# A change to a kernel

A Trainium2 kernel in raw Bass. Each change is traced through the code before it is run; then its result is given, and at the end why.

## The inputs

From the reference program:

~~~python
D_MODEL = 1024
BATCH = 1
SEQ = 1024
DEPTH = 2
DEC_BATCH = 1
DEC_SEQ = 512
PAST_LEN = 128
GRID_W = 64
Q_BLOCK = 128
EPS = 1e-6
ROPE_THETA = 10000.0
NEG_INF = -1e30
A_HEADS = 8
A_HEAD_DIM = 64
DILATED_CONFIGS = ((128, 1), (512, 4), (2048, 16))
MLA_HEADS = 8
MLA_Q_RANK = 256
MLA_KV_RANK = 128
MLA_NOPE_DIM = 64
MLA_ROPE_DIM = 32
MLA_V_DIM = 64
C_HEADS = 16
C_KV_HEADS = 4
C_HEAD_DIM = 64
A_WIDTH = A_HEADS * A_HEAD_DIM
B_WIDTH = MLA_HEADS * MLA_V_DIM
AB_WIDTH = A_WIDTH + B_WIDTH
SPLIT_AB = list(np.cumsum([A_WIDTH, A_WIDTH, A_WIDTH, MLA_Q_RANK, MLA_KV_RANK, MLA_ROPE_DIM]))
IN_AB = 3 * A_WIDTH + MLA_Q_RANK + MLA_KV_RANK + MLA_ROPE_DIM + AB_WIDTH
C_WIDTH = C_HEADS * C_HEAD_DIM
C_KV_WIDTH = C_KV_HEADS * C_HEAD_DIM
SPLIT_C = list(np.cumsum([C_WIDTH, C_KV_WIDTH, C_KV_WIDTH]))
IN_C = C_WIDTH + 2 * C_KV_WIDTH + C_WIDTH
N_EVEN_LAYERS = (DEPTH + 1) // 2
N_ODD_LAYERS = DEPTH // 2
kernel_name = "hybrid_dilated_mla_axial_gqa_encoder"
def setup_inputs(seed: int = 0) -> dict:
    key = jax.random.key(seed)
    ks = jax.random.split(key, 16)
    def w(k, shape, fan_in):
        return jax.random.normal(k, shape, jnp.float32) * (fan_in ** -0.5)
    def gain(k, shape):
        return 1.0 + 0.05 * jax.random.normal(k, shape, jnp.float32)
    return {
        "x_prompt": jax.random.normal(ks[0], (BATCH, SEQ, D_MODEL), jnp.float32),
        "x_sample": jax.random.normal(ks[1], (DEC_BATCH, DEC_SEQ, D_MODEL), jnp.float32),
        "norm_pre": gain(ks[2], (DEPTH, D_MODEL)),
        "norm_post": gain(ks[3], (DEPTH, D_MODEL)),
        "w_in_ab": w(ks[4], (N_EVEN_LAYERS, D_MODEL, IN_AB), D_MODEL),
        "mla_q_norm": gain(ks[5], (N_EVEN_LAYERS, MLA_Q_RANK)),
        "w_uq": w(ks[6], (N_EVEN_LAYERS, MLA_Q_RANK, MLA_HEADS * (MLA_NOPE_DIM + MLA_ROPE_DIM)), MLA_Q_RANK),
        "mla_kv_norm": gain(ks[7], (N_EVEN_LAYERS, MLA_KV_RANK)),
        "w_ukv": w(ks[8], (N_EVEN_LAYERS, MLA_KV_RANK, MLA_HEADS * (MLA_NOPE_DIM + MLA_V_DIM)), MLA_KV_RANK),
        "w_out_ab": w(ks[9], (N_EVEN_LAYERS, AB_WIDTH, D_MODEL), AB_WIDTH),
        "w_in_c": w(ks[10], (N_ODD_LAYERS, D_MODEL, IN_C), D_MODEL),
        "c_q_norm": gain(ks[11], (N_ODD_LAYERS, C_HEAD_DIM)),
        "c_k_norm": gain(ks[12], (N_ODD_LAYERS, C_HEAD_DIM)),
        "w_out_c": w(ks[13], (N_ODD_LAYERS, C_WIDTH, D_MODEL), C_WIDTH),
    }
def setup_inputs(seed=0):
    import zlib
    import numpy as np
    out = dict(_drawn_inputs(seed))
    spreads = {}
    factors = {'mla_q_norm': 3.33}
    for name, (base, spread) in spreads.items():
        noise = np.random.default_rng([zlib.crc32(name.encode()), seed]).standard_normal(out[name].shape)
        drawn = base * np.exp(spread * noise) if base else spread * noise
        out[name] = __import__('jax').numpy.asarray(drawn.astype(out[name].dtype))
    for name, factor in factors.items():
        out[name] = (out[name] * factor).astype(out[name].dtype)
    return out
~~~

## The kernel

This version passes the check below. Parts that the changes do not touch are left out, as marked.

~~~python
from contextlib import ExitStack
import concourse.bass as bass
from concourse import mybir
F32 = mybir.dt.float32
F32R = mybir.dt.float32r
ALU = mybir.AluOpType
ACT = mybir.ActivationFunctionType
AX_X = mybir.AxisListType.X
P = 128
D = 1024
KT = D // P
SEQ, DEC = 1024, 512
T = SEQ + DEC
CH = 512
NC = T // CH
TT = T // P
EPS = 1e-6
HD = 64
ROPE = 32
BW = 1920
AUG = 8
SWAP16 = [(i + 16) % 32 for i in range(32)]
def ds(start, size):
    return bass.ds(start, size)
def wait_count(eng, sem, value):
    if isinstance(value, int) and value <= 0:
        return
    eng.wait_ge(sem, value)
# ... lines 29 to 38 left out
class Arena:
    def __init__(self, nc):
        self.nc, self.sems = nc, []
    def sem(self, name):
        self.sems.append(self.nc.alloc_semaphore(name=name))
        return self.sems[-1]
# ... lines 45 to 48 left out
    def scope(self):
        return Scope(self.nc)
class Scope(ExitStack):
# ... lines 52 to 54 left out
    def sb(self, name, shape, dtype=F32):
        return self.enter_context(self.nc.sbuf_tensor(name, shape, dtype))
    def both(self, name, shape):
        offset = (self.nc.sbuf_base + 31) // 32 * 32
        plain = self.sb(name, shape)
        return plain, self.nc.alloc_sbuf_tensor_at(f"{name}_r", shape, F32R, offset=offset)
    def banks(self, name, count):
        return self.enter_context(self.nc.psum_tensor(name, [P, count * CH], F32))
def project(nc, ar, tag, x, rstd, tiles, gain, groups, values, consts, src=None, tabs=None):
    XH, XF, XL = x
    ones, epst, arrays = consts
    x_in = [ar.sem(f"{tag}_x_in{c}") for c in range(NC)]
    x_sq, x_sum, x_sd, x_rstd, x_h, x_hi = (ar.sem(f"{tag}_x_{n}") for n in ("sq", "sum", "sd", "rstd", "h", "hi"))
    x_lo_v, x_lo_p = ar.sem(f"{tag}_x_lo_v"), ar.sem(f"{tag}_x_lo_p")
    NT = sum(g[2] for g in groups)
    raw_in = [ar.sem(f"{tag}_w_in{i}") for i in range(2)]
    w_scaled, w_hi, w_ready = ar.sem(f"{tag}_w_scaled"), ar.sem(f"{tag}_w_hi"), ar.sem(f"{tag}_w_ready")
    acc_ready = ar.sem(f"{tag}_acc_ready")
    acc_read = {g[1]: ar.sem(f"{tag}_acc_read{g[1]}") for g in groups}
    acc_read[NT] = ar.sem(f"{tag}_acc_read_v")
    v_used = ar.sem(f"{tag}_v_used")
    hi_ready = ar.sem(f"{tag}_hi_ready")
    stored = [ar.sem(f"{tag}_stored{i}") for i in range(3)]
    g_exp, g_one, g_rcp = ar.sem(f"{tag}_g_exp"), ar.sem(f"{tag}_g_one"), ar.sem(f"{tag}_g_rcp")
    has_qk = any(g[0] == "qk" for g in groups)
    if has_qk:
        q_raw, q_sum, q_sd, q_rstd = (ar.sem(f"{tag}_q_{x}") for x in ("raw", "sum", "sd", "rstd"))
        q_sw, q_cos, q_sin, q_rot, q_done, q_lo, q_seen = (
            ar.sem(f"{tag}_q_{x}") for x in ("sw", "cos", "sin", "rot", "done", "lo", "seen"))
    hi0, qk0, nh, nq = {}, {}, 0, 0
    for kind, t0, nt, _ in groups:
        hi0[t0], qk0[t0] = nh, nq
# ... lines 87 to 92 stand in the diff
        wg = sc.sb(f"{tag}_wg", [P, D])
        wh = [sc.sb(f"{tag}_wh{i}", [P, D], F32R) for i in range(2)]
        wl = [sc.sb(f"{tag}_wl{i}", [P, D], F32R) for i in range(2)]
        sh, sl, ta, tb = ([sc.sb(f"{tag}_{n}{i}", [P, CH]) for i in range(3)] for n in ("sh", "sl", "ta", "tb"))
        if src is not None:
# ... lines 98 to 109 left out
        bank = [acc[:, i * CH:(i + 1) * CH] for i in range(6)]
        sums = [ssb[:, i * CH:(i + 1) * CH] for i in range(2)]
        block = sc.enter_context(nc.Block())
        def cols(c):
            return slice(c * CH, (c + 1) * CH)
# ... lines 115 to 121 left out
        def _(sp):
# ... lines 123 to 137 left out
            for kind, t0, nt, opt in groups:
                final = t0 + nt == NT
                def pair(i, first, last):
                    for b in range(2):
                        tl = i * 2 + b
# ... lines 143 to 149 stand in the diff
                            else:
                                sp.wait_ge(acc_read[t0], tl * 3 + (c + 1))
# ... lines 152 to 158 stand in the diff
            nhd = values["heads"]
            def store_half(half):
                for i in range(6 * half, 6 * half + 6):
                    sp.wait_ge(acc_read[NT], i + 1)
                    for part, stage in (("hi", sh), ("lo", sl)):
                        sp.dma_start(values[part].rearrange("h p i d -> p h i d")[:, :, i, :],
                                     stage[i % 3][:, 0:nhd * HD].rearrange("p (h d) -> p h d", d=HD)
                                     ).then_inc(stored[i % 3], 16)
            for u in range(VU):
                b = (NT + u) % 2
                sp.wait_ge(w_ready, NT + u - 1)
                sp.dma_start(raw[b][:, 0:W], values["w"][u % (VU // 2)]).then_inc(raw_in[b], 16)
                if u == VU // 2 + 1:
# ... lines 172 to 178 stand in the diff
                def v(x):
                    return x[:, 0:w].rearrange("p (k n) -> p k n", k=g.shape[1])
                gb = g.unsqueeze(2).to_broadcast([P, g.shape[1], w // g.shape[1]])
                pool.wait_ge(raw_in[b], counts[1])
                wait_count(pool, free_sem, counts[0])
                nc.gpsimd.tensor_tensor(v(wh[b]), v(raw[b]), gb, ALU.mult).then_inc(w_hi, 1)
                wait_count(pool, w_ready, t)
                nc.gpsimd.tensor_tensor(v(wg), v(raw[b]), gb, ALU.mult).then_inc(w_scaled, 1)
# ... lines 187 to 191 left out
            lo = x_split(pool, x_lo_p, nc.gpsimd, 1)
# ... lines 193 to 197 left out
            for kind, t0, nt, opt in groups:
                final = t0 + nt == NT
                def pair(i, first, last):
                    for b in range(2):
                        tl = i * 2 + b
# ... lines 203 to 205 left out
                        for c in range(NC if kind == "qk" else 0):
                            m = tl * 3 + (qk0[t0] + c)
                            pc = slice((c * CH) % SEQ, (c * CH) % SEQ + CH)
                            pool.wait_ge(q_sw, m + 1)
                            nc.gpsimd.tensor_tensor(ta[c][:], ta[c][:], tabs[opt["cos"]][1][:, pc], ALU.mult
                                                    ).then_inc(q_cos, 1)
                            nc.gpsimd.tensor_tensor(tb[c][:], tb[c][:], tabs[opt["sin"]][1][:, pc], ALU.mult
                                                    ).then_inc(q_sin, 1)
                steps(pool, nt // 2, pair)
            for u in range(VU):
                W = values["w"].shape[2]
# ... lines 217 to 225 left out
        def _(pe):
# ... lines 227 to 275 left out
            W = values["w"].shape[2] // 2
# ... lines 277 to 295 left out
        def _(act):
# ... lines 297 to 318 left out
            for kind, t0, nt, opt in groups:
                scale = opt.get("scale", 1.0)
                if kind == "gate" and nq:
                    act.wait_ge(q_lo, nq)
                def sd(m, slot):
# ... lines 324 to 327 left out
                def hi(m, c, uses, nhi):
                    act.wait_ge(q_done, m + 1)
                    wait_count(act, stored[c], uses)
                    nc.scalar.activation(sh[c][:].bitcast(F32R), ta[c][:], ACT.Copy).then_inc(hi_ready, 1)
                def pair(i, first, last):
                    for b in range(2):
                        tl = i * 2 + b
                        t = tl + t0
                        for c in range(NC):
# ... lines 337 to 347 stand in the diff
                                wait_count(act, g_rcp, tl * 3 + (c - 2))
                                nc.scalar.activation(ta[c][:], products, ACT.Exp, scale=-1.0).then_inc(g_exp, 1)
                            elif kind == "qk":
                                wait_count(act, q_lo, m - 2)
                                nc.scalar.activation(ta[c][:], products, ACT.Copy).then_inc(q_raw, 1)
# ... lines 353 to 360 left out
                    if kind == "qk" and last:
                        mm = qk0[t0] + 3 * nt
                        sd(mm - 1, 1)
                        hi(mm - 2, 1, (t0 + nt - 1) * 32, mm - 2)
                        hi(mm - 1, 2, (t0 + nt - 1) * 32, mm - 1)
                steps(act, nt // 2, pair)
# ... lines 367 to 373 stand in the diff
        def _(dve):
            lo_tile = x_split(dve, x_lo_v, nc.vector, 0)
            for c in range(NC):
                if src is not None:
                    dve.wait_ge(x_in[c], 16)
                    dve.wait_ge(x_sd, c + 1)
                    nc.vector.reciprocal(rstd[:, cols(c)], rstd[:, cols(c)]).then_inc(x_rstd, 1)
# ... lines 381 to 391 left out
            for kind, t0, nt, opt in groups:
                scale = opt.get("scale", 1.0)
# ... lines 394 to 402 left out
                def lo(m, c):
                    dve.wait_ge(hi_ready, hi0[t0] - qk0[t0] + m + 1)
                    dve.wait_ge(q_done, m + 1)
                    nc.vector.tensor_tensor(sl[c][:].bitcast(F32R), ta[c][:], sh[c][:], ALU.subtract
                                            ).then_inc(q_lo, 1)
                def pair(i, first, last):
                    for b in range(2):
                        tl = i * 2 + b
                        t = tl + t0
                        for c in range(NC):
                            products = bank[3 * b + c]
                            m = tl * 3 + (qk0[t0] + c)
                            if kind == "split":
                                dve.wait_ge(hi_ready, tl * 3 + (hi0[t0] + c + 1))
                                nc.vector.scalar_tensor_tensor(out=sl[c][:].bitcast(F32R), in0=products, scalar=scale,
                                                               in1=sh[c][:], op0=ALU.mult, op1=ALU.subtract
                                                               ).then_inc(acc_read[t0], 1)
                            elif kind == "gate":
                                g = tl * 3 + (c + 1)
                                dve.wait_ge(g_exp, g)
                                nc.vector.tensor_scalar(ta[c][:], ta[c][:], 1.0, None, ALU.add).then_inc(g_one, 1)
# ... lines 424 to 430 stand in the diff
                                wait_apart(dve, q_raw, m + 1, q_seen)
                                nc.vector.stream_shuffle(tb[c][:], ta[c][:], SWAP16).then_inc(q_sw, 1)
                                if not (first and lag < 2):
                                    lo(m - 2, (c - 2) % 3)
                                if not (first and lag < 1):
                                    norm_rope(m - 1, (c - 1) % 3, (lag - 1) % 2)
                    if kind == "qk" and last:
                        mm = qk0[t0] + 3 * nt
# ... lines 439 to 441 left out
                if kind in ("split", "gate", "qk"):
                    steps(dve, nt // 2, pair)
            for i in range(TT):
                W = values["w"].shape[2] // 2
# ... lines 446 to 481 stand in the diff
        sums = [ssb[:, i * CH:(i + 1) * CH] for i in range(2)]
# ... lines 483 to 658 stand in the diff
    NP, NS = SEQ // P, DEC // P
    LAG = 3
    NU = 2 * NP + NS
    MAXES = {3: (0, 1), 4: (2, 3), 5: (4, 5, 6), 6: (7, 8, 9), 7: (10, 11, 12), 8: (13, 14, 15),
# ... lines 663 to 683 left out
    with ar.scope() as sc:
        KS = P if stacked else KQ
        Q1 = [sc.sb(f"{tag}_Q1{i}", [P, T], F32R) for i in range(2)]
        K2 = [sc.sb(f"{tag}_K2{i}", [P, T], F32R) for i in range(2)]
        Q3 = [sc.sb(f"{tag}_Q3{i}", [P, T], F32R) for i in range(2)]
# ... lines 689 to 695 left out
        MH = sc.sb(f"{tag}_MH", [P, NP, 2])
        M = sc.sb(f"{tag}_M", [P, 2 * AUG])
# ... lines 698 to 708 left out
        SM = sc.banks(f"{tag}_SM", 2)
        OP = sc.banks(f"{tag}_OP", 2)
# ... lines 711 to 982 left out
def output_projection(nc, ar, l, S, A, Y, rstd_next, gpost, ones, epst, xin, xout):
# ... lines 984 to 986 left out
    NB = 5
# ... lines 988 to 991 left out
    w_hi, w_lo = ar.sem(f"{tag}_w_hi"), ar.sem(f"{tag}_w_lo")
# ... lines 993 to 999 left out
    sum_ready, sd_ready = ar.sem(f"{tag}_sum_ready"), ar.sem(f"{tag}_sd_ready")
    rstd_ready, next_ready = ar.sem(f"{tag}_rstd_ready"), ar.sem(f"{tag}_next_ready")
# ... lines 1002 to 1006 left out
    with ar.scope() as sc:
        WH = sc.sb(f"{tag}_WH", [P, KT, D], F32R)
        WF, WL = sc.both(f"{tag}_WL", [P, KT, D])
        XH = [sc.sb(f"{tag}_XH{i}", [P, KT, CH], F32R) for i in range(2)]
        EF, ER = sc.both(f"{tag}_extra", [P, KT, CH])
        G = [sc.sb(f"{tag}_G{i}", [P, CH]) for i in range(2)]
        R = [sc.sb(f"{tag}_res{i}", [P, CH]) for i in range(2)]
        sq = [sc.sb(f"{tag}_sq{i}", [P, CH]) for i in range(2)]
# ... lines 1015 to 1023 left out
        sums = sc.banks(f"{tag}_sums", 1)
        block = sc.enter_context(nc.Block())
        def cols(c):
            return slice(c * CH, (c + 1) * CH)
# ... lines 1028 to 1189 left out
        def _(dve):
# ... lines 1191 to 1199 left out
            for period, t, g, a, p, x in stages():
# ... lines 1201 to 1229 left out
                if a is not None and t > 0:
                    dve.wait_ge(y_sq, a * KT + t + 1)
                    wait_count(dve, y_added, a * (KT - 1) + t - 1)
                    nc.vector.tensor_tensor(sq_sum[:], sq_sum[:], sq[t % 2][:], ALU.add).then_inc(y_added, 1)
def build_trunk(nc, A):
    ar = Arena(nc)
    def scratch(name, shape):
        return nc.dram_tensor(name, shape, F32, kind="Internal").ap()
    S = {"O": scratch("att_out", [32 * HD, T]),
         "Z": scratch("att_den", [32, T]),
# ... lines 1240 to 1250 stand in the diff
        ones = sc.sb("ones", [P, P])
        epst = sc.sb("epst", [P, 1])
        gpre = [sc.sb(f"gpre{l}", [P, KT]) for l in range(2)]
        gpost = [sc.sb(f"gpost{l}", [P, KT]) for l in range(2)]
# ... lines 1255 to 1268 stand in the diff
            return S[name, part][ds(h, 1), :, :, :].rearrange("a p i d -> (a p) i d")
        def load_v(name, h, B):
            return [(B["VH"][:, :, 0:HD], values_of(name, "hi", h)), (B["VL"][:, :, 0:HD], values_of(name, "lo", h))]
        attention(nc, ar, "a", A, 8, 2,
                  lambda h, i, j, B: [(B["Q1"][0:HD, :], per_head("qA", "hi", h, HD)),
                                      (B["Q1"][HD:P, :], per_head("qA", "hi", h, HD)),
                                      (B["K2"][0:HD, :], per_head("kA", "hi", h, HD)),
                                      (B["K2"][HD:P, :], per_head("kA", "lo", h, HD))],
                  lambda h, i, j, B: [(B["Q3"][0:HD, :], per_head("qA", "lo", h, HD)),
# ... lines 1278 to 1290 stand in the diff
            rstd = s1.sb("rstd1", [P, T])
            output_projection(nc, ar, 0, S, A, Y, rstd, gpost[0], ones, epst, A["xT"], S["X1"])
            project(nc, ar, "p1", (s1.sb("XH1", [P, KT, T], F32R), *Y), rstd, A["w_tiles1"], gpre[1],
                    [("qk", 0, 8, {"hi": S["qC", "hi"], "lo": S["qC", "lo"], "cos": "cos_q", "sin": "sin_q"}),
# ... lines 1295 to 1347 left out
def kernel(x_prompt, x_sample, norm_pre, norm_post, w_in_ab, mla_q_norm, w_uq, mla_kv_norm, w_ukv,
# ... lines 1349 to 1353 left out
        return w.reshape(KT, P, -1, P).transpose(2, 1, 0, 3).reshape(-1, P, D)
    def value_units(w):
        return w.reshape(KT // 2, 2, P, -1).transpose(0, 2, 1, 3).reshape(KT // 2, P, -1)
    def columns(g):
# ... lines 1358 to 1365 stand in the diff
    arrays = {
        "xT": np.concatenate([np.asarray(x_prompt)[0].T, np.asarray(x_sample)[0].T], axis=1),
# ... lines 1368 to 1374 stand in the diff
        "g_lat": np.concatenate([columns(np.asarray(mla_q_norm)[0]), columns(np.asarray(mla_kv_norm)[0])], axis=1),
        "g_heads": np.stack([np.concatenate([g, g]) for g in (gq, gq[swap], gk, gk[swap])], axis=1),
    }
    arrays.update(shape_constants())
    arrays = {k: np.ascontiguousarray(v) for k, v in arrays.items()}
    nc = bacc.Bacc("TRN2", target_bir_lowering=False, num_devices=1)
    A = {k: nc.dram_tensor(f"in_{k}", v.shape, mybir.dt.from_np(v.dtype), kind="ExternalInput").ap()
         for k, v in arrays.items()}
    A["yT"] = nc.dram_tensor("yT", (D, T), F32, kind="ExternalOutput").ap()
# ... lines 1384 to 1387 left out
~~~

## The check

Each version is built for the chip and then run in the instruction-level simulator with its race detector on. The run must end, and the outputs must be finite and agree with the reference within bounds. A version can fail by a data race, a semaphore race, a deadlock, NaN or inf, wrong values, a read of memory that it has not written, or a refusal by the build. The simulator fills memory that was never written with NaN and refuses most reads of bytes that still belong to an earlier tile.

## Change 1, to the kernel above

~~~diff
--- before.py
+++ after.py
@@ -87,6 +87,7 @@
         nh += 3 * nt if kind in ("split", "qk") else 0
         nq += 3 * nt if kind == "qk" else 0
     vhi0 = nh
+    K = sum(g[2] for g in groups if g[0] == "keep")
     VU = KT
     with ar.scope() as sc:
         raw = [sc.sb(f"{tag}_raw{i}", [P, D]) for i in range(2)]
@@ -143,7 +144,7 @@
                         t = tl + t0
                         if not (final and last):
                             load(t + 2, b)
-                        for c in range(NC):
+                        for c in range(NC if kind != "keep" else 0):
                             rows = ds(tl * P, P)
                             if kind == "qk":
                                 sp.wait_ge(q_lo, tl * 3 + (qk0[t0] + c + 1))
@@ -152,7 +153,7 @@
                             if kind in ("split", "qk"):
                                 sp.dma_start(opt["hi"][rows, cols(c)], sh[c][:]).then_inc(stored[c], 16)
                                 sp.dma_start(opt["lo"][rows, cols(c)], sl[c][:]).then_inc(stored[c], 16)
-                            elif kind in ("raw", "gate"):
+                            else:
                                 sp.dma_start(opt["out"][rows, cols(c)], sh[c][:]).then_inc(stored[c], 32)
                 steps(sp, nt // 2, pair)
             W = values["w"].shape[2]
@@ -172,7 +173,7 @@
                     store_half(0)
             store_half(1)
             for c in range(3):
-                sp.wait_ge(stored[c], 32 * (NT + TT // 3))
+                sp.wait_ge(stored[c], 32 * (NT - K + TT // 3))
         @block.gpsimd
         def _(pool):
             def split(t, b, w, g, counts, free_sem=acc_ready):
@@ -337,11 +338,11 @@
                             products = bank[3 * b + c]
                             act.wait_ge(acc_ready, t * 3 + (c + 1))
                             m = tl * 3 + (qk0[t0] + c)
-                            if kind == "raw":
-                                wait_count(act, stored[c], t * 32)
-                                nc.scalar.activation(sh[c][:], products, ACT.Copy).then_inc(acc_read[t0], 1)
+                            if kind == "keep":
+                                nc.scalar.activation(opt["out"][:, ds(tl, 1), cols(c)].rearrange("p a n -> p (a n)"),
+                                                     products, ACT.Copy).then_inc(acc_read[t0], 1)
                             elif kind == "split":
-                                wait_count(act, stored[c], t * 32)
+                                wait_count(act, stored[c], (t - K) * 32)
                                 nc.scalar.activation(sh[c][:].bitcast(F32R), products, ACT.Copy, scale=scale
                                                      ).then_inc(hi_ready, 1)
                             elif kind == "gate":
@@ -367,7 +368,7 @@
             for i in range(TT):
                 W = values["w"].shape[2] // 2
                 act.wait_ge(acc_ready, 3 * NT + i + 1)
-                act.wait_ge(stored[i % 3], 32 * (NT + i // 3))
+                act.wait_ge(stored[i % 3], 32 * (NT - K + i // 3))
                 nc.scalar.activation(sh[i % 3][:, 0:W].bitcast(F32R), bank[i % 6][:, 0:W], ACT.Copy
                                      ).then_inc(hi_ready, 1)
         @block.vector
@@ -424,7 +425,7 @@
                                 dve.wait_ge(g_one, g)
                                 nc.vector.reciprocal(tb[c][:], ta[c][:]).then_inc(g_rcp, 1)
                                 dve.wait_ge(g_rcp, g)
-                                wait_count(dve, stored[c], t * 32)
+                                wait_count(dve, stored[c], (t - K) * 32)
                                 nc.vector.tensor_tensor(sh[c][:], products, tb[c][:], ALU.mult).then_inc(acc_read[t0], 1)
                             elif kind == "qk":
                                 lag = 3 * b + c
@@ -446,36 +447,43 @@
                 dve.wait_ge(hi_ready, vhi0 + i + 1)
                 nc.vector.tensor_tensor(sl[i % 3][:, 0:W].bitcast(F32R), bank[i % 6][:, 0:W],
                                         sh[i % 3][:, 0:W], ALU.subtract).then_inc(acc_read[NT], 1)
-def latent_projections(nc, ar, S, A, ones, epst):
+def latent_projections(nc, ar, S, A, latent, ones, epst):
     scale = float(HD + ROPE) ** -0.5
-    W3 = [("q", h, c) for h in range(8) for c in range(NC)] + [("k", j, c) for j in range(4) for c in range(NC)] \
-        + [("v", i, 0) for i in range(TT)]
-    units = [("r", 0, c) for c in range(NC)] + W3
-    lat_in = [ar.sem(f"l_in{c}") for c in range(NC)]
+    chunk_units = [[("r", 0, c), ("R", 0, c), ("R", 1, c)] + [("q", j, c) for j in range(4)]
+                   + [("k", j, c) for j in range(4)] + [("v", 4 * c + j, c) for j in range(4)] for c in range(NC)]
+    units = sum(chunk_units, [])
+    n_units = len(units)
+    products = [u for u in range(n_units) if units[u][0] != "r"]
+    ropes = [u for u in range(n_units) if units[u][0] in "rR"]
+    finish_order = []
+    for u in range(n_units + 2):
+        if u < n_units and u not in ropes:
+            finish_order.append(u)
+        if u - 2 in ropes:
+            finish_order.append(u - 2)
+    place = {u: i for i, u in enumerate(finish_order)}
+    NST = 4
     w_in, tab_in = ar.sem("l_w_in"), ar.sem("l_tab_in")
     sq_ready, sum_ready, sd_ready, rstd_ready = (ar.sem(f"l_{x}") for x in ("sq", "sum", "sd", "rstd"))
     n_ready, n_hi, n_lo = ar.sem("l_n"), ar.sem("l_n_hi"), ar.sem("l_n_lo")
-    w_mul, w_hi, w_lo = ar.sem("l_w_mul"), ar.sem("l_w_hi"), ar.sem("l_w_lo")
+    w_mul, w_lo = ar.sem("l_w_mul"), ar.sem("l_w_lo")
     mm_done, u_raw, u_sw, u_cos, u_sin, u_rot, u_hi, u_lo = (
         ar.sem(f"l_u_{x}") for x in ("mm", "raw", "sw", "cos", "sin", "rot", "hi", "lo"))
-    stored = [ar.sem(f"l_stored{i}") for i in range(3)]
-    roped = {u: sum(x[0] in "qr" for x in units[:u]) for u in range(len(units) + 1)}
+    stored = [ar.sem(f"l_stored{i}") for i in range(NST)]
+    LF, LR = latent
     with ar.scope() as sc:
-        L = sc.sb("l_L", [P, 4, T])
-        CH_ = sc.sb("l_ch", [P, 3, T], F32R)
-        CL_ = sc.sb("l_cl", [P, 3, T], F32R)
+        LH = sc.sb("l_high", [P, 3, T], F32R)
         wr = sc.sb("l_wr", [P, 2560])
         wh = sc.sb("l_wh", [P, 2560], F32R)
         wl = sc.sb("l_wl", [P, 2560], F32R)
         g = sc.sb("l_g", [P, 3])
         cos, sin = sc.sb("l_cos", [P, SEQ]), sc.sb("l_sin", [P, SEQ])
         sq = [sc.sb(f"l_sq{i}", [P, CH]) for i in range(2)]
-        sd = sc.sb("l_sd", [P, 2, CH])
-        nt_ = [sc.sb(f"l_nt{i}", [P, CH]) for i in range(2)]
-        ta = [sc.sb(f"l_ta{i}", [P, CH]) for i in range(3)]
-        tb = [sc.sb(f"l_tb{i}", [P, CH]) for i in range(3)]
-        sh = [sc.sb(f"l_sh{i}", [P, CH]) for i in range(3)]
-        sl = [sc.sb(f"l_sl{i}", [P, CH]) for i in range(3)]
+        sd = [sc.sb(f"l_sd{i}", [P, 2, CH]) for i in range(2)]
+        ta = [sc.sb(f"l_ta{i}", [P, CH]) for i in range(2)]
+        tb = [sc.sb(f"l_tb{i}", [P, CH]) for i in range(2)]
+        sh = [sc.sb(f"l_sh{i}", [P, CH]) for i in range(NST)]
+        sl = [sc.sb(f"l_sl{i}", [P, CH]) for i in range(NST)]
         acc = sc.banks("l_acc", 6)
         ssb = sc.banks("l_ssb", 2)
         bank = [acc[:, i * CH:(i + 1) * CH] for i in range(6)]
@@ -483,176 +491,225 @@
         block = sc.enter_context(nc.Block())
         def cols(c):
             return slice(c * CH, (c + 1) * CH)
-        def rows(kind):
-            return {"q": slice(0, 96), "k": slice(0, P), "v": slice(0, P), "r": slice(64, 96)}[kind]
+        def rows(u):
+            return slice(0, ROPE if units[u][0] == "r" else P)
+        def bank_of(u):
+            return bank[products.index(u) % 6]
+        parts = ((0, 2), (2, 1))
         @block.sync
         def _(sp):
-            for c in range(NC):
-                sp.dma_start(L[:, :, cols(c)], S["latent"].rearrange("(k p) t -> p k t", p=P)[:, :, cols(c)]
-                             ).then_inc(lat_in[c], 16)
             sp.dma_start(wr[:, 0:1536].rearrange("p (k n) -> p k n", k=2),
                          A["w_uq"].rearrange("(k p) n -> p k n", p=P)).then_inc(w_in, 16)
             sp.dma_start(wr[:, 1536:2560], A["w_ukv"]).then_inc(w_in, 16)
             sp.dma_start(g[:], A["g_lat"]).then_inc(w_in, 16)
             sp.dma_start(cos[:], A["cosB"]).then_inc(tab_in, 16)
             sp.dma_start(sin[:], A["sinB"]).then_inc(tab_in, 16)
-            for u, (kind, j, c) in enumerate(units):
-                sp.wait_ge(u_lo, u + 1)
-                s = u % 3
+            for i, u in enumerate(finish_order):
+                kind, j, c = units[u]
+                sp.wait_ge(u_lo, i + 1)
+                s = i % NST
                 for part, st in (("hi", sh), ("lo", sl)):
-                    if kind == "q":
-                        dst, src = S["qB", part][j * 96:(j + 1) * 96, cols(c)], st[s][0:96, :]
-                    elif kind == "k":
-                        dst, src = S["kB", part][j * P:(j + 1) * P, cols(c)], st[s][:]
-                    elif kind == "r":
-                        dst, src = S["krB", part][:, cols(c)], st[s][64:96, :]
+                    src = st[s][rows(u), :]
+                    if kind == "v":
+                        dst = S["vB", part].rearrange("h p i d -> p h i d")[:, :, j, :]
+                        src = src.rearrange("p (h d) -> p h d", d=HD)
                     else:
-                        dst = S["vB", part].rearrange("h p i d -> p h i d")[:, :, j, :]
-                        src = st[s][:].rearrange("p (h d) -> p h d", d=HD)
+                        n = ROPE if kind == "r" else P
+                        name = {"q": "qB", "R": "qrB", "k": "kB", "r": "krB"}[kind]
+                        dst = S[name, part][j * n:(j + 1) * n, cols(c)]
                     sp.dma_start(dst, src).then_inc(stored[s], 16)
-            for s in range(3):
-                sp.wait_ge(stored[s], 32 * len(range(s, len(units), 3)))
-        parts = ((0, 2), (2, 1))
+            for s in range(NST):
+                sp.wait_ge(stored[s], 32 * len(range(s, n_units, NST)))
         @block.gpsimd
         def _(pool):
+            def weights(c0, c1, gb, shape, done):
+                def v(x):
+                    return x[:, c0:c1].rearrange("p (k n) -> p k n", k=shape)
+                for i, out in enumerate((wh, wr)):
+                    nc.gpsimd.tensor_tensor(v(out), v(wr), gb, ALU.mult).then_inc(w_mul, 1)
+                pool.wait_ge(w_mul, 2 * done)
+                nc.gpsimd.tensor_tensor(wl[:, c0:c1], wr[:, c0:c1], wh[:, c0:c1].bitcast(F32), ALU.subtract
+                                        ).then_inc(w_lo, 1)
+            def low_parts(c):
+                for k in range(3):
+                    pool.wait_ge(n_hi, 3 * c + k + 1)
+                    nc.gpsimd.tensor_tensor(LR[:, k, cols(c)], LF[:, k, cols(c)], LH[:, k, cols(c)].bitcast(F32),
+                                            ALU.subtract).then_inc(n_lo, 1)
+                pool.wait_ge(n_lo, 3 * c + 3)
+            def rope(c):
+                for u in ropes:
+                    if units[u][2] != c:
+                        continue
+                    i, r = ropes.index(u), rows(u)
+                    s, pc = i % 2, slice((c * CH) % SEQ, (c * CH) % SEQ + CH)
+                    pool.wait_ge(u_sw, i + 1)
+                    wait_count(pool, u_sin, i)
+                    nc.gpsimd.tensor_tensor(ta[s][r, :], ta[s][r, :], cos[r, pc], ALU.mult).then_inc(u_cos, 1)
+                    nc.gpsimd.tensor_tensor(tb[s][r, :], tb[s][r, :], sin[r, pc], ALU.mult).then_inc(u_sin, 1)
+                pool.wait_ge(u_sin, 3 * c + 3)
             pool.wait_ge(w_in, 48)
-            gb = g[:, 0:2].unsqueeze(2).to_broadcast([P, 2, 768])
-            for out in (wh, wr):
-                nc.gpsimd.tensor_tensor(out[:, 0:1536].rearrange("p (k n) -> p k n", k=2),
-                                        wr[:, 0:1536].rearrange("p (k n) -> p k n", k=2), gb, ALU.mult
-                                        ).then_inc(w_mul, 1)
-                nc.gpsimd.tensor_tensor(out[:, 1536:2560], wr[:, 1536:2560], g[:, 2:3].to_broadcast([P, 1024]),
-                                        ALU.mult).then_inc(w_mul, 1)
-            pool.wait_ge(w_mul, 4)
-            nc.gpsimd.tensor_tensor(wl[:], wr[:], wh[:].bitcast(F32), ALU.subtract).then_inc(w_lo, 1)
-            pool.wait_ge(w_lo, 1)
+            weights(0, 1536, g[:, 0:2].unsqueeze(2).to_broadcast([P, 2, 768]), 2, 1)
+            low_parts(0)
+            weights(1536, 2560, g[:, 2:3].unsqueeze(2).to_broadcast([P, 1, 1024]), 1, 2)
+            pool.wait_ge(w_lo, 2)
+            low_parts(1)
             pool.wait_ge(tab_in, 32)
-            for u, (kind, j, c) in enumerate(units):
-                if kind in "qr":
-                    s, k = u % 3, roped[u]
-                    pc = slice((c * CH) % SEQ, (c * CH) % SEQ + CH)
-                    pool.wait_ge(u_sw, k + 1)
-                    nc.gpsimd.tensor_tensor(ta[s][64:96, :], ta[s][64:96, :], cos[64:96, pc], ALU.mult
-                                            ).then_inc(u_cos, 1)
-                    nc.gpsimd.tensor_tensor(tb[s][64:96, :], tb[s][64:96, :], sin[64:96, pc], ALU.mult
-                                            ).then_inc(u_sin, 1)
+            rope(0)
+            low_parts(2)
+            rope(1)
+            rope(2)
         @block.tensor
         def _(pe):
-            n = 0
-            for c in range(NC):
+            def statistics(c):
+                n = 3 * c
                 for q, (k0, nk) in enumerate(parts):
-                    x = 2 * c + q
-                    wait_count(pe, sd_ready, x - 1)
+                    wait_count(pe, sd_ready, 2 * c + q - 1)
                     for k in range(nk):
                         pe.wait_ge(sq_ready, n + 1)
                         nc.tensor.matmul(sums[q], ones[:], sq[n % 2][:], start=(k == 0), stop=(k == nk - 1)
                                          ).then_inc(sum_ready, 1)
                         n += 1
-            pe.wait_ge(w_lo, 1)
-            pe.wait_ge(n_lo, 9)
-            for w, (kind, j, c) in enumerate(W3):
-                u = w + 3
-                wait_count(pe, u_raw, u - 5)
-                b = bank[w % 6]
-                if kind == "q":
+            def unit(u):
+                kind, j, c = units[u]
+                w = products.index(u)
+                if w >= 6:
+                    before = products[w - 6]
+                    if before in ropes:
+                        pe.wait_ge(u_raw, ropes.index(before) + 1)
+                    else:
+                        pe.wait_ge(u_lo, place[before] + 1)
+                out = bank_of(u)
+                if kind in "qR":
                     for k in range(2):
-                        ws = slice(k * 768 + j * 96, k * 768 + (j + 1) * 96)
-                        for i, (a, x) in enumerate(((wh, CH_), (wh, CL_), (wl, CH_))):
-                            mm = nc.tensor.matmul(b[0:96, :], a[:, ws], x[:, k, cols(c)],
+                        o = k * 768 + (512 if kind == "R" else 0) + j * P
+                        for i, (a, x) in enumerate(((wh, LH), (wh, LR), (wl, LH))):
+                            mm = nc.tensor.matmul(out, a[:, o:o + P], x[:, k, cols(c)],
                                                   start=(k == 0 and i == 0), stop=(k == 1 and i == 2))
                 elif kind == "k":
                     ws = slice(1536 + j * P, 1536 + (j + 1) * P)
-                    for i, (a, x) in enumerate(((wh, CH_), (wh, CL_), (wl, CH_))):
-                        mm = nc.tensor.matmul(b, a[:, ws], x[:, 2, cols(c)], start=(i == 0), stop=(i == 2))
+                    for i, (a, x) in enumerate(((wh, LH), (wh, LR), (wl, LH))):
+                        mm = nc.tensor.matmul(out, a[:, ws], x[:, 2, cols(c)], start=(i == 0), stop=(i == 2))
                 else:
                     tok = slice(j * P, (j + 1) * P)
-                    for i, (x, a) in enumerate(((CH_, wh), (CL_, wh), (CH_, wl))):
-                        mm = nc.tensor.matmul(b, x[:, 2, tok], a[:, 2048:2560], start=(i == 0), stop=(i == 2))
+                    for i, (x, a) in enumerate(((LH, wh), (LR, wh), (LH, wl))):
+                        mm = nc.tensor.matmul(out, x[:, 2, tok], a[:, 2048:2560], start=(i == 0), stop=(i == 2))
                 mm.then_inc(mm_done, 1)
+            def chunk(c):
+                if c == 0:
+                    pe.wait_ge(w_lo, 1)
+                pe.wait_ge(n_lo, 3 * c + 3)
+                for u in range(n_units):
+                    if units[u][2] == c and units[u][0] != "r":
+                        if units[u] == ("k", 0, 0):
+                            pe.wait_ge(w_lo, 2)
+                        unit(u)
+            statistics(0)
+            statistics(1)
+            chunk(0)
+            statistics(2)
+            chunk(1)
+            chunk(2)
         @block.scalar
         def _(act):
-            n = m = 0
-            for c in range(NC):
-                act.wait_ge(lat_in[c], 16)
-                for q, (k0, nk) in enumerate(parts):
-                    for k in range(k0, k0 + nk):
-                        wait_count(act, sum_ready, n - 1)
-                        nc.scalar.activation(sq[n % 2][:], L[:, k, cols(c)], ACT.Square).then_inc(sq_ready, 1)
-                        n += 1
+            def statistics(c):
+                for k in range(3):
+                    n = 3 * c + k
+                    wait_count(act, sum_ready, n - 1)
+                    nc.scalar.activation(sq[n % 2][:], LF[:, k, cols(c)], ACT.Square).then_inc(sq_ready, 1)
                 for q, (k0, nk) in enumerate(parts):
                     act.wait_ge(sum_ready, 3 * c + k0 + nk)
-                    wait_count(act, n_ready, 3 * c)
-                    nc.scalar.activation(sd[:, q, :], sums[q], ACT.Sqrt, bias=epst[:], scale=1.0 / (nk * P)
+                    wait_count(act, n_ready, 3 * (c - 1))
+                    nc.scalar.activation(sd[c % 2][:, q, :], sums[q], ACT.Sqrt, bias=epst[:], scale=1.0 / (nk * P)
                                          ).then_inc(sd_ready, 1)
+            def high_parts(c):
                 for k in range(3):
-                    act.wait_ge(n_ready, m + 1)
-                    nc.scalar.activation(CH_[:, k, cols(c)], nt_[m % 2][:], ACT.Copy).then_inc(n_hi, 1)
-                    m += 1
-            def hi(u):
-                kind, s = units[u][0], u % 3
-                if kind in "qr":
-                    act.wait_ge(u_rot, roped[u] + 1)
-                wait_count(act, stored[s], 32 * (u // 3))
-                act.wait_ge(u_raw, u + 1)
-                nc.scalar.activation(sh[s][rows(kind), :].bitcast(F32R), ta[s][rows(kind), :], ACT.Copy
-                                     ).then_inc(u_hi, 1)
-            for u, (kind, j, c) in enumerate(units):
-                s = u % 3
-                wait_count(act, u_lo, u - 2)
-                if kind == "r":
-                    nc.scalar.activation(ta[s][64:96, :], L[64:96, 3, cols(c)], ACT.Copy).then_inc(u_raw, 1)
+                    act.wait_ge(n_ready, 3 * c + k + 1)
+                    nc.scalar.activation(LH[:, k, cols(c)], LF[:, k, cols(c)], ACT.Copy).then_inc(n_hi, 1)
+            def finish(u):
+                i = place[u]
+                wait_count(act, stored[i % NST], 32 * (i // NST))
+                if u in ropes:
+                    act.wait_ge(u_rot, ropes.index(u) + 1)
+                    src = ta[ropes.index(u) % 2][rows(u), :]
                 else:
-                    act.wait_ge(mm_done, u - 2)
-                    nc.scalar.activation(ta[s][rows(kind), :], bank[(u - 3) % 6][rows(kind), :], ACT.Copy,
-                                         scale=scale if kind == "q" else 1.0).then_inc(u_raw, 1)
-                if u >= 2:
-                    hi(u - 2)
-            hi(len(units) - 2)
-            hi(len(units) - 1)
+                    act.wait_ge(mm_done, products.index(u) + 1)
+                    src = bank_of(u)
+                nc.scalar.activation(sh[i % NST][rows(u), :].bitcast(F32R), src, ACT.Copy,
+                                     scale=scale if units[u][0] == "q" else 1.0).then_inc(u_hi, 1)
+            def chunk(c):
+                for u in range(n_units):
+                    if units[u][2] == c:
+                        if u in ropes:
+                            i = ropes.index(u)
+                            if i >= 2:
+                                act.wait_ge(u_lo, place[ropes[i - 2]] + 1)
+                            if units[u][0] == "r":
+                                nc.scalar.activation(ta[i % 2][0:ROPE, :], LF[0:ROPE, 3, cols(c)], ACT.Copy
+                                                     ).then_inc(u_raw, 1)
+                            else:
+                                act.wait_ge(mm_done, products.index(u) + 1)
+                                nc.scalar.activation(ta[i % 2][:], bank_of(u), ACT.Copy, scale=scale
+                                                     ).then_inc(u_raw, 1)
+                        else:
+                            finish(u)
+                        if u - 2 in ropes:
+                            finish(u - 2)
+            statistics(0)
+            statistics(1)
+            high_parts(0)
+            high_parts(1)
+            chunk(0)
+            statistics(2)
+            high_parts(2)
+            chunk(1)
+            chunk(2)
         @block.vector
         def _(dve):
-            m = 0
-            for c in range(NC):
-                dve.wait_ge(lat_in[c], 16)
+            def normalise(c):
                 dve.wait_ge(sd_ready, 2 * c + 2)
-                nc.vector.reciprocal(sd[:, 0, :], sd[:, 0, :]).then_inc(rstd_ready, 1)
-                nc.vector.reciprocal(sd[:, 1, :], sd[:, 1, :]).then_inc(rstd_ready, 1)
+                s = sd[c % 2]
+                nc.vector.reciprocal(s[:, 0, :], s[:, 0, :]).then_inc(rstd_ready, 1)
+                nc.vector.reciprocal(s[:, 1, :], s[:, 1, :]).then_inc(rstd_ready, 1)
                 dve.wait_ge(rstd_ready, 2 * c + 2)
                 for k in range(3):
-                    wait_count(dve, n_lo, m - 1)
-                    nc.vector.tensor_tensor(nt_[m % 2][:], L[:, k, cols(c)], sd[:, k // 2, :], ALU.mult
+                    nc.vector.tensor_tensor(LF[:, k, cols(c)], LF[:, k, cols(c)], s[:, k // 2, :], ALU.mult
                                             ).then_inc(n_ready, 1)
-                    dve.wait_ge(n_hi, m + 1)
-                    dve.wait_ge(n_ready, m + 1)
-                    nc.vector.tensor_tensor(CL_[:, k, cols(c)], nt_[m % 2][:], CH_[:, k, cols(c)].bitcast(F32),
-                                            ALU.subtract).then_inc(n_lo, 1)
-                    m += 1
-            def rot(u):
-                kind, s = units[u][0], u % 3
-                if kind in "qr":
-                    dve.wait_ge(u_cos, roped[u] + 1)
-                    dve.wait_ge(u_sin, roped[u] + 1)
-                    nc.vector.tensor_tensor(ta[s][64:96, :], ta[s][64:96, :], tb[s][64:96, :], ALU.add
-                                            ).then_inc(u_rot, 1)
-            def lo(u):
-                kind, s = units[u][0], u % 3
-                dve.wait_ge(u_hi, u + 1)
-                if kind in "qr":
-                    dve.wait_ge(u_rot, roped[u] + 1)
-                r = rows(kind)
-                nc.vector.tensor_tensor(sl[s][r, :].bitcast(F32R), ta[s][r, :], sh[s][r, :], ALU.subtract
-                                        ).then_inc(u_lo, 1)
-            for u, (kind, j, c) in enumerate(units):
-                if kind in "qr":
-                    dve.wait_ge(u_raw, u + 1)
-                    nc.vector.stream_shuffle(tb[u % 3][64:96, :], ta[u % 3][64:96, :], SWAP16).then_inc(u_sw, 1)
-                if u >= 1:
-                    rot(u - 1)
-                if u >= 2:
-                    lo(u - 2)
-            rot(len(units) - 1)
-            lo(len(units) - 2)
-            lo(len(units) - 1)
+            def rotate(u):
+                i = ropes.index(u)
+                r, s = rows(u), i % 2
+                dve.wait_ge(u_cos, i + 1)
+                dve.wait_ge(u_sin, i + 1)
+                nc.vector.tensor_tensor(ta[s][r, :], ta[s][r, :], tb[s][r, :], ALU.add).then_inc(u_rot, 1)
+            def finish(u):
+                i, r = place[u], rows(u)
+                dve.wait_ge(u_hi, i + 1)
+                out, hi = sl[i % NST][r, :].bitcast(F32R), sh[i % NST][r, :]
+                if u in ropes:
+                    dve.wait_ge(u_rot, ropes.index(u) + 1)
+                    nc.vector.tensor_tensor(out, ta[ropes.index(u) % 2][r, :], hi, ALU.subtract).then_inc(u_lo, 1)
+                else:
+                    nc.vector.scalar_tensor_tensor(out=out, in0=bank_of(u), in1=hi, op0=ALU.mult, op1=ALU.subtract,
+                                                   scalar=scale if units[u][0] == "q" else 1.0).then_inc(u_lo, 1)
+            def chunk(c):
+                for u in range(n_units):
+                    if units[u][2] == c:
+                        if u in ropes:
+                            i = ropes.index(u)
+                            r = rows(u)
+                            dve.wait_ge(u_raw, i + 1)
+                            nc.vector.stream_shuffle(tb[i % 2][r, :], ta[i % 2][r, :], SWAP16).then_inc(u_sw, 1)
+                        if u - 1 in ropes:
+                            rotate(u - 1)
+                        if u not in ropes:
+                            finish(u)
+                        if u - 2 in ropes:
+                            finish(u - 2)
+            normalise(0)
+            normalise(1)
+            chunk(0)
+            normalise(2)
+            chunk(1)
+            chunk(2)
 def attention(nc, ar, tag, A, heads, unroll, load_a, load_b, n_a, n_b, KQ, o_head0, S, biased=False):
     stacked = KQ == HD
     KA = KQ + AUG
@@ -1240,11 +1297,10 @@
          ("RZ", "hi"): scratch("att_rden_hi", [32, T]),
          ("RZ", "lo"): scratch("att_rden_lo", [32, T]),
          "X1": scratch("x_mid", [D, T]),
-         "latent": scratch("latent", [4 * P, T]),
          "gate0": scratch("silu_gate0", [D, T]), "gate1": scratch("silu_gate1", [D, T])}
     for part in ("hi", "lo"):
         for name, shape in (("qA", [512, T]), ("kA", [512, T]), ("vA", [8, P, TT, HD]),
-                            ("qB", [8 * 96, T]), ("kB", [512, T]), ("krB", [ROPE, T]), ("vB", [8, P, TT, HD]),
+                            ("qB", [512, T]), ("qrB", [256, T]), ("kB", [512, T]), ("krB", [ROPE, T]), ("vB", [8, P, TT, HD]),
                             ("qC", [1024, T]), ("kC", [256, T]), ("vC", [4, P, TT, HD])):
             S[name, part] = scratch(f"{name}_{part}", shape)
     with ar.scope() as sc:
@@ -1255,14 +1311,17 @@
         set_up(nc, ar, ones, epst, gpre, gpost, A)
         consts = (ones, epst, A)
         with ar.scope() as s1:
-            XH = s1.sb("XH0", [P, KT, T], F32R)
-            project(nc, ar, "p0", (XH, *s1.both("XL0", [P, KT, T])), s1.sb("rstd0", [P, T]), A["w_tiles0"], gpre[0],
-                    [("split", 0, 4, {"hi": S["qA", "hi"], "lo": S["qA", "lo"], "scale": HD ** -0.5}),
-                     ("split", 4, 4, {"hi": S["kA", "hi"], "lo": S["kA", "lo"]}),
-                     ("raw", 8, 4, {"out": S["latent"]}),
-                     ("gate", 12, 8, {"out": S["gate0"]})],
-                    {"w": A["wv0"], "heads": 8, "hi": S["vA", "hi"], "lo": S["vA", "lo"]}, consts, src=A["xT"])
-        latent_projections(nc, ar, S, A, ones, epst)
+            latent = s1.both("latent", [P, 4, T])
+            with ar.scope() as s2:
+                XH = s2.sb("XH0", [P, KT, T], F32R)
+                project(nc, ar, "p0", (XH, *s2.both("XL0", [P, KT, T])), s2.sb("rstd0", [P, T]), A["w_tiles0"],
+                        gpre[0],
+                        [("keep", 0, 4, {"out": latent[0]}),
+                         ("split", 4, 4, {"hi": S["qA", "hi"], "lo": S["qA", "lo"], "scale": HD ** -0.5}),
+                         ("split", 8, 4, {"hi": S["kA", "hi"], "lo": S["kA", "lo"]}),
+                         ("gate", 12, 8, {"out": S["gate0"]})],
+                        {"w": A["wv0"], "heads": 8, "hi": S["vA", "hi"], "lo": S["vA", "lo"]}, consts, src=A["xT"])
+            latent_projections(nc, ar, S, A, latent, ones, epst)
         def per_head(name, part, h, n):
             return S[name, part][ds(h * n, n), :]
         def values_of(name, part, h):
@@ -1278,13 +1337,15 @@
                                       (B["K3"][0:HD, :], per_head("kA", "hi", h, HD))] + load_v("vA", h, B),
                   4, 4, HD, 0, S, biased=True)
         attention(nc, ar, "b", A, 8, 2,
-                  lambda h, i, j, B: [(B["Q1"][0:96, :], per_head("qB", "hi", h, 96)),
+                  lambda h, i, j, B: [(B["Q1"][0:HD, :], per_head("qB", "hi", h, HD)),
+                                      (B["Q1"][HD:96, :], per_head("qrB", "hi", h, ROPE)),
                                       (B["K3"][0:HD, :], per_head("kB", "hi", h, HD)),
                                       (B["K3"][HD:96, :], S["krB", "hi"])],
                   lambda h, i, j, B: [(B["K2"][0:HD, :], per_head("kB", "lo", h, HD)),
                                       (B["K2"][HD:96, :], S["krB", "lo"]),
-                                      (B["Q3"][0:96, :], per_head("qB", "lo", h, 96))] + load_v("vB", h, B),
-                  3, 5, 96, 8, S)
+                                      (B["Q3"][0:HD, :], per_head("qB", "lo", h, HD)),
+                                      (B["Q3"][HD:96, :], per_head("qrB", "lo", h, ROPE))] + load_v("vB", h, B),
+                  4, 6, 96, 8, S)
         ar.recycle()
         with ar.scope() as s1:
             Y = s1.both("Y0", [P, KT, T])
@@ -1358,8 +1419,9 @@
         return g.reshape(-1, P).T
     w0, w1 = np.asarray(w_in_ab)[0], np.asarray(w_in_c)[0]
     kr = w0[:, 1920:1952]
-    cols0 = np.concatenate([w0[:, 0:1024], w0[:, 1536:1920], kr, kr, kr, kr, w0[:, 1952:2976]], axis=1)
+    cols0 = np.concatenate([w0[:, 1536:1920], kr, kr, kr, kr, w0[:, 0:1024], w0[:, 1952:2976]], axis=1)
     cols1 = np.concatenate([w1[:, 0:1280], w1[:, 1536:2560]], axis=1)
+    wq = np.asarray(w_uq)[0].reshape(2 * P, 8, HD + ROPE)
     wk = np.asarray(w_ukv)[0].reshape(P, 8, 2, HD)
     gq, gk = np.asarray(c_q_norm)[0], np.asarray(c_k_norm)[0]
     swap = np.arange(HD) // 32 * 32 + (np.arange(HD) + 16) % 32
@@ -1368,7 +1430,7 @@
         "w_tiles0": feature_tiles(cols0), "wv0": value_units(w0[:, 1024:1536]),
         "w_tiles1": feature_tiles(cols1), "wv1": value_units(w1[:, 1280:1536]),
         "w_out0": feature_tiles(np.asarray(w_out_ab)[0]), "w_out1": feature_tiles(np.asarray(w_out_c)[0]),
-        "w_uq": np.asarray(w_uq)[0],
+        "w_uq": np.concatenate([wq[:, :, 0:HD].reshape(2 * P, 512), wq[:, :, HD:].reshape(2 * P, 256)], axis=1),
         "w_ukv": np.concatenate([wk[:, :, 0].reshape(P, 512), wk[:, :, 1].reshape(P, 512)], axis=1),
         "gpre": np.stack([columns(g) for g in np.asarray(norm_pre)]),
         "gpost": np.stack([columns(g) for g in np.asarray(norm_post)]),
~~~

### Trace

1. The diff in order.
- `project`: new constant `K`, the number of tiles in "keep" groups. SP skips stores for keep. `stored` thresholds become `(t - K) * 32` and `32 * (NT - K + ...)`. ACT writes keep products straight into SBUF `opt["out"]`.
- `latent_projections`: new unit list (15 per chunk, with rope units "r" and "R"), `finish_order`, `place` and `NST = 4` stages for sh/sl. ta/tb drop from three buffers to two. LF/LR are aliases of `latent`. All five engine programs are rewritten around chunks; `l_w_hi` is removed.
- `build_trunk`: DRAM "latent" is removed and "qrB" added, with "qB" now 512 rows. `latent` is allocated in s1 and project runs in s2. Attention b gets extra loads (4, 6).
- `kernel`: `cols0` and `w_uq` columns are permuted.

2. Do the `stored` counts still match in p0? K = 4 and NT = 20. The first split tile is t = 4, so its wait is (4-4)*32 = 0, and nothing has been stored. At the first gate tile, t = 12, the wait is 256; eight split tiles gave each `stored[c]` 8*32 = 256. The value stage waits for 32*(16+0) = 512, from 16 stored tiles. `hi0` is 0 for t0 = 0, 0 for t0 = 4 and 12 for t0 = 8, because "keep" adds nothing to `nh`. For p1, K = 0 and nothing moves. The counts agree.

3. Is the keep destination legal and written in full? ACT writes `opt["out"][:, ds(tl, 1), cols(c)]` with tl = 0..3 and c = 0..2, all of [P, 4, T], as fp32 from PSUM, which ScalarE may read. `cols0` now begins with 1536:1920 (three tiles: q latent 2, kv latent 1), then kr four times, so LF[:, 3] holds kr in every 32-partition group. Reading `LF[0:ROPE, 3, ...]` is therefore the right data. PE's wait on keep's `acc_read` is in lines left out.

4. Space in the projection scope: latent 24576, XH0 and XL0 98304, rstd 6144, raw/wg/wh/wl 28672, stages 24576, together 182272 bytes plus small and unseen tensors. The total cannot be formed; the printed part leaves about 30 KB below 208 KiB. In `latent_projections` the sum is 24576 + 18432 + 30720 + 8192 + 4096 + 8192 + 8192 + 16384, far below it.

5. Statistics and normalising. ACT `statistics(0)` makes three squares; PE answers with sum_ready 1..3; ACT then does two Sqrts, so sd_ready = 2. ACT `statistics(1)` waits on n_ready for 3*(1-1) = 0, none. PE's q = 0 matmul of chunk 1 waits sd_ready ≥ 1, and q = 1 waits ≥ 2. DVE `normalise(0)` needs sd_ready 2 and gives n_ready 3; `normalise(1)` needs 4 and gives 6. ACT `high_parts(0)` and `(1)` give n_hi 6. DVE overwrites LF only after the squares, since sd_ready follows sum_ready, which follows sq_ready. These start without a circular wait.

6. Pool: `weights(0, 1536, ...)` gives w_mul 2 then w_lo 1; `low_parts(0)` needs n_hi 1..3 and gives n_lo 3. The second weights call reaches w_mul 4 and w_lo 2, then `low_parts(1)`. After that it enters `rope(0)`, needing u_sw 1, 2, 3. LR is written over LF element by element after ACT read it, closed by `pool.wait_ge(n_hi, 3 * c + k + 1)`. PE `chunk(0)` starts at w_lo 1 and n_lo 3.

7. Unit indices. Chunk 0: u = 0 is r, 1 and 2 are R, 3..6 q, 7..10 k, 11..14 v. `ropes` = 0, 1, 2, 15, 16, 17, 30, 31, 32. Building `finish_order`: u = 0 and 1 add nothing; u = 2 is a rope and adds 0; u = 3 adds 3 then 1; u = 4 adds 4 then 2; then 5 onward. So place[0] = 0, place[3] = 1, place[1] = 2, place[4] = 3, place[2] = 4. ACT's and DVE's finish calls follow this same order, so the stage indices agree.

8. Can two ta buffers carry three ropes in a row? ACT `chunk(0)`:
- u = 0: i = 0, Copy to ta[0], u_raw = 1. `u - 2` is -2, no finish.
- u = 1: i = 1, waits mm_done ≥ 1, writes ta[1], u_raw = 2. No finish.
- u = 2: i = 2, so `act.wait_ge(u_lo, place[ropes[i - 2]] + 1)` is u_lo ≥ 1. Only after it come the third u_raw and then `finish(0)`, which makes u_hi = 1.

9. Who raises u_lo to 1? Only DVE's `finish` does. DVE `chunk(0)`:
- u = 0: u_raw ≥ 1, shuffle, u_sw = 1.
- u = 1: u_raw ≥ 2, shuffle, u_sw = 2, then `rotate(0)` after Pool's cos and sin, u_rot = 1.
- u = 2: `dve.wait_ge(u_raw, i + 1)` is u_raw ≥ 3. `finish(0)` is later in this same trip.
So ACT holds at u_lo ≥ 1 with u_raw = 2, while DVE holds at u_raw ≥ 3 with u_lo = 0. Even if DVE passed, its `finish(0)` needs u_hi ≥ 1, and ACT issues that after its own blocked wait. Both queues run in order, so neither can step past.

10. Could another increment break it? u_raw is incremented only in ACT `chunk`, and u_lo only in DVE `finish`. Pool is at u_sw ≥ 3, PE soon stops at its bank reuse wait, and SP waits u_lo ≥ 1. Nothing else supplies either count. The wait value is a plain Python integer, 1, so `wait_ge` is really emitted.

11. Remaining places. Bank reuse at w = 6 waits on `u_raw` or `u_lo` of the product six earlier and is sound in itself. The permuted `w_uq` gives q at 0..511 and rope at 512..767 per k half, matching the `o` offsets, and the attention loads count 4 and 4 + 2. The size-one `rearrange` in keep joins one row of 512; no printed line refuses it.

12. Weighing. The projection changes close. The cycle between ACT and DVE at the third rope unit of chunk 0 holds on every schedule and comes before any attention work. An unseen build refusal is the only likely rival. The forecast is a hang in `latent_projections`.

Verdict before the run: it deadlocks (chance of passing: 3 in 100).

### Result

The version deadlocked.

~~~text
DeadlockException: Deadlock detected!
simulate(): machine quiescent with 41 timeline(s) still parked — deadlock:
  core 0 I-3018: parked on SemWait { wait: SyncWait { sync_type: semaphore, id: 150, ant_name: Some("l_u_lo"), wait_mode: sem_ge_imm, wait_value: Some(1), wait_reg: None }, receive_overhead_ns: 0 }
  core 0 I-3191: parked on SemWait { wait: SyncWait { sync_type: semaphore, id: 145, ant_name: Some("l_u_sw"), wait_mode: sem_ge_imm, wait_value: Some(3), wait_reg: None }, receive_overhead_ns: 8 }
  core 0 I-3288: parked on SemWait { wait: SyncWait { sync_type: semaphore, id: 144, ant_name: Some("l_u_raw"), wait_mode: sem_ge_imm, wait_value: Some(3), wait_reg: None }, receive_overhead_ns: 29 }
~~~

## Trying a fix

Step 9 found it: I-3018 is ACT's wait for `l_u_lo` 1, I-3288 DVE's for `l_u_raw` 3, and I-3191 Pool's for `l_u_sw` 3 follows. A repair must finish rope 0 before rope 2 reuses `ta[0]`; moving one "q" between does so without another buffer.

~~~diff
--- before.py
+++ after.py
@@ -450,5 +450,5 @@
 def latent_projections(nc, ar, S, A, latent, ones, epst):
     scale = float(HD + ROPE) ** -0.5
-    chunk_units = [[("r", 0, c), ("R", 0, c), ("R", 1, c)] + [("q", j, c) for j in range(4)]
+    chunk_units = [[("r", 0, c), ("R", 0, c), ("q", 0, c), ("R", 1, c)] + [("q", j, c) for j in range(1, 4)]
                    + [("k", j, c) for j in range(4)] + [("v", 4 * c + j, c) for j in range(4)] for c in range(NC)]
     units = sum(chunk_units, [])
~~~

At u = 2 ACT and DVE now run `finish(2)` and `finish(0)`, raising `u_lo` to 2. At u = 3 ACT needs exactly 2, then gives `u_raw` 3. `finish_order`, `ropes` and `products` are rebuilt from the same 15 units per chunk, so stage and bank counts follow, and space is unchanged. The main remaining risk is values first reached now, especially the rows of `cosB` and `sinB` outside 64:96, filled in code left out. Chance of passing: 85 in 100.

The patched version passed the check.

The pass confirms the new order end to end, including the rope tables' rows that the forecast left open as lying in code left out. "A repair must finish rope 0 before rope 2 reuses `ta[0]`" is too strong: a third buffer would remove that reuse. The patch cures the cycle and keeps the change; it gives up only the three adjacent rope units. It was not run on a chip.

The try's labels for two of the parked waits do not hold, though the cycle is the one of step 9. The message names no engine and, as printed, shows three of its 41 parked timelines. With instructions numbered in the order in which the code writes them, I-3018 comes before Pool's I-3191, while ACT's block is written after Pool's. It fits SP's first `sp.wait_ge(u_lo, i + 1)`. I-3288 is only 97 numbers after Pool's wait, and DVE's block follows all of PE's and ACT's. It fits PE's bank wait for `u_raw` 3 at `w` = 7. These three waits follow from the cycle; the waits of ACT and DVE that form it are read from the code.

## Why change 1 failed

The rule comes from the code: no step of a buffer's release may sit, in any in-order queue, behind a wait that itself depends on that release. Before the change three `ta`/`tb` buffers went round by `u % 3`, and ACT waited for `u_lo` ≥ `u - 2`, which DVE's `lo(u - 3)` supplies one trip earlier. A chip would hang too: the Trainium skill's page "Debugging Trainium Hangs" lists unsatisfiable semaphore waits as a cause, and nothing in the failing code breaks the cycle (not run).

The trace in hindsight. The verdict was right, and steps 8 and 9 decided it. Step 3 left PE's wait on keep's `acc_read` open because its lines are omitted; step 4 could not form the full space total; step 11 had no printed line on the size-one `rearrange`. The message names a deadlock inside `latent_projections`, so the version built. The patched version leaves the keep write, the permuted columns and the space layout of `project` as the change made them, so its pass supports those parts together in the simulator, though no run tested any of them alone.

To carry over. When units that need a recycled buffer are reordered or their buffers are cut, count how many come in a row before the first release. Then walk the queue of every engine that takes part in that release, to see that none of its steps stands behind a wait that needs the release.
